# Rework of the closing RMSNorm and output stores: folded Newton constants, root taken straight from the squares, last token tile finished in column halves

A Trainium2 kernel in raw Bass, reviewed for correctness before it was run.

## The reference

~~~python
import jax, jax.numpy as jnp
from jax import lax
import numpy as np
D_MODEL = 1024
BATCH = 1
SEQ = 1024
DEPTH = 1
POOL_WIDTH = D_MODEL // 2
POOL_WINDOWS = (2, 4, 8, 16)
POOL_GROUP = POOL_WIDTH // len(POOL_WINDOWS)
LRU_WIDTH = D_MODEL - POOL_WIDTH
LRU_HEADS = 8
LRU_HEAD_DIM = LRU_WIDTH // LRU_HEADS
CONV_WIDTH = 4
LRU_C = 8.0
MIX_WIDTH = POOL_WIDTH + LRU_WIDTH
IN_WIDTH = POOL_WIDTH + 2 * LRU_WIDTH
D_FF = ((8 * D_MODEL // 3 + 255) // 256) * 256
EPS = 1e-6
kernel_name = "hymba_pool_rglru_block"
def rmsnorm(x, g):
    xf = x.astype(jnp.float32)
    y = xf * lax.rsqrt(jnp.mean(xf * xf, axis=-1, keepdims=True) + EPS)
    return (y * g.astype(jnp.float32)).astype(x.dtype)
def pool_mixer(u, pool_w, pool_scale):
    B, S, _ = u.shape
    uf = u.astype(jnp.float32)
    pos = jnp.arange(1, S + 1, dtype=jnp.float32)[None, :, None]
    outs = []
    for g, w in enumerate(POOL_WINDOWS):
        ug = uf[..., g * POOL_GROUP:(g + 1) * POOL_GROUP]
        cs = jnp.cumsum(ug, axis=1)
        lag = jnp.pad(cs[:, :S - w], ((0, 0), (w, 0), (0, 0)))
        mean = (cs - lag) / jnp.minimum(pos, float(w))
        outs.append(mean - ug)
    d = jnp.stack(outs, axis=2)
    y = jnp.einsum('bsgc,gcd->bsgd', d, pool_w.astype(jnp.float32)).reshape(B, S, POOL_WIDTH)
    return (y * pool_scale.astype(jnp.float32)).astype(u.dtype)
def causal_depthwise_conv(u, w, b):
    C = u.shape[-1]
    y = lax.conv_general_dilated(
        u, w[:, None, :].astype(u.dtype), window_strides=(1,),
        padding=[(CONV_WIDTH - 1, 0)], dimension_numbers=('NWC', 'WIO', 'NWC'),
        feature_group_count=C)
    return y + b.astype(u.dtype)
def _lin_combine(c1, c2):
    a1, b1 = c1
    a2, b2 = c2
    return a1 * a2, a2 * b1 + b2
def rg_lru(xc, w_a, b_a, w_i, b_i, lam):
    B, S, C = xc.shape
    xf = xc.astype(jnp.float32)
    xh = xf.reshape(B, S, LRU_HEADS, LRU_HEAD_DIM)
    r = jax.nn.sigmoid(jnp.einsum('bshc,hcd->bshd', xh, w_a.astype(jnp.float32)).reshape(B, S, C) + b_a.astype(jnp.float32))
    i = jax.nn.sigmoid(jnp.einsum('bshc,hcd->bshd', xh, w_i.astype(jnp.float32)).reshape(B, S, C) + b_i.astype(jnp.float32))
    log_a = -LRU_C * r * jax.nn.softplus(-lam.astype(jnp.float32))
    a = jnp.exp(log_a)
    mult = jnp.sqrt(jnp.maximum(-jnp.expm1(2.0 * log_a), 0.0))
    bterm = mult * (i * xf)
    _, h = lax.associative_scan(_lin_combine, (a, bterm), axis=1)
    return h.astype(xc.dtype)
def setup_inputs(seed: int = 0) -> dict:
    key = jax.random.key(seed)
    ks = jax.random.split(key, 24)
    f32 = jnp.float32
    def nrm(k, shape, fan_in):
        return jax.random.normal(k, shape, f32) * (fan_in ** -0.5)
    def gain(k, shape):
        return 1.0 + 0.05 * jax.random.normal(k, shape, f32)
    x = jax.random.normal(ks[0], (BATCH, SEQ, D_MODEL), f32)
    ln1_g = gain(ks[1], (DEPTH, D_MODEL))
    w_in = nrm(ks[2], (DEPTH, D_MODEL, IN_WIDTH), D_MODEL)
    pool_w = nrm(ks[3], (DEPTH, len(POOL_WINDOWS), POOL_GROUP, POOL_GROUP), POOL_GROUP)
    pool_scale = 1.0 + 0.1 * jax.random.normal(ks[4], (DEPTH, POOL_WIDTH), f32)
    conv_w = nrm(ks[5], (DEPTH, CONV_WIDTH, LRU_WIDTH), CONV_WIDTH)
    conv_b = 0.02 * jax.random.normal(ks[6], (DEPTH, LRU_WIDTH), f32)
    w_a = nrm(ks[7], (DEPTH, LRU_HEADS, LRU_HEAD_DIM, LRU_HEAD_DIM), LRU_HEAD_DIM)
    b_a = 0.02 * jax.random.normal(ks[8], (DEPTH, LRU_WIDTH), f32)
    w_i = nrm(ks[9], (DEPTH, LRU_HEADS, LRU_HEAD_DIM, LRU_HEAD_DIM), LRU_HEAD_DIM)
    b_i = 0.02 * jax.random.normal(ks[10], (DEPTH, LRU_WIDTH), f32)
    u = jax.random.uniform(ks[11], (DEPTH, LRU_WIDTH), f32, minval=0.9, maxval=0.999)
    s = u ** (1.0 / LRU_C)
    lam = jnp.log(s) - jnp.log1p(-s)
    gn_pool_g = gain(ks[12], (DEPTH, POOL_WIDTH))
    gn_lru_g = gain(ks[13], (DEPTH, LRU_WIDTH))
    w_out = nrm(ks[14], (DEPTH, MIX_WIDTH, D_MODEL), MIX_WIDTH)
    ln2_g = gain(ks[15], (DEPTH, D_MODEL))
    w_ffn_gate = nrm(ks[16], (DEPTH, D_MODEL, D_FF), D_MODEL)
    w_ffn_up = nrm(ks[17], (DEPTH, D_MODEL, D_FF), D_MODEL)
    w_ffn_down = nrm(ks[18], (DEPTH, D_FF, D_MODEL), D_FF)
    lnf_g = gain(ks[19], (D_MODEL,))
    return {"x": x, "ln1_g": ln1_g, "w_in": w_in, "pool_w": pool_w, "pool_scale": pool_scale,
            "conv_w": conv_w, "conv_b": conv_b, "w_a": w_a, "b_a": b_a, "w_i": w_i, "b_i": b_i,
            "lam": lam, "gn_pool_g": gn_pool_g, "gn_lru_g": gn_lru_g, "w_out": w_out,
            "ln2_g": ln2_g, "w_ffn_gate": w_ffn_gate, "w_ffn_up": w_ffn_up,
            "w_ffn_down": w_ffn_down, "lnf_g": lnf_g}
def reference(x, ln1_g, w_in, pool_w, pool_scale, conv_w, conv_b, w_a, b_a, w_i, b_i,
              lam, gn_pool_g, gn_lru_g, w_out, ln2_g, w_ffn_gate, w_ffn_up, w_ffn_down, lnf_g):
    h = x
    for l in range(DEPTH):
        n = rmsnorm(h, ln1_g[l])
        proj = n @ w_in[l]
        u_pool = proj[..., :POOL_WIDTH]
        u_lru = proj[..., POOL_WIDTH:POOL_WIDTH + LRU_WIDTH]
        u_gate = proj[..., POOL_WIDTH + LRU_WIDTH:]
        y_pool = pool_mixer(u_pool, pool_w[l], pool_scale[l])
        xc = causal_depthwise_conv(u_lru, conv_w[l], conv_b[l])
        y_lru = rg_lru(xc, w_a[l], b_a[l], w_i[l], b_i[l], lam[l]) * jax.nn.gelu(u_gate)
        mix = jnp.concatenate([rmsnorm(y_pool, gn_pool_g[l]), rmsnorm(y_lru, gn_lru_g[l])], axis=-1)
        h = h + mix @ w_out[l]
        n2 = rmsnorm(h, ln2_g[l])
        h = h + (jax.nn.silu(n2 @ w_ffn_gate[l]) * (n2 @ w_ffn_up[l])) @ w_ffn_down[l]
    return rmsnorm(h, lnf_g)
_drawn_inputs = setup_inputs
def setup_inputs(seed=0):
    import zlib
    import numpy as np
    out = dict(_drawn_inputs(seed))
    spreads = {}
    factors = {'b_a': 21.86, 'b_i': 8.0}
    for name, (base, spread) in spreads.items():
        noise = np.random.default_rng([zlib.crc32(name.encode()), seed]).standard_normal(out[name].shape)
        drawn = base * np.exp(spread * noise) if base else spread * noise
        out[name] = __import__('jax').numpy.asarray(drawn.astype(out[name].dtype))
    for name, factor in factors.items():
        out[name] = (out[name] * factor).astype(out[name].dtype)
    return out
~~~

## The kernel before

This version passed the check below.

Parts that the change does not touch are left out, as marked.

~~~python
from contextlib import ExitStack
import concourse.bass as bass
from concourse import mybir
F32 = mybir.dt.float32
F32R = mybir.dt.float32r
ALU = mybir.AluOpType
AX = mybir.AxisListType
ACT = mybir.ActivationFunctionType
P = 128
KIB = 1024
def hymba_pool_rglru_block(nc, x, ln1_g, w_in, pool_w, pool_scale, conv_w, conv_b, w_a, b_a, w_i, b_i,
                           lam, gn_pool_g, gn_lru_g, w_out, ln2_g, w_gate, w_up, w_down, lnf_g, out):
    S, D = x.shape[1], x.shape[2]
    HALF = S // 2
    TT = S // P
    KT = D // P
    GW = pool_w.shape[1] * pool_w.shape[2]
    GT = GW // P
    TAPS = conv_w.shape[1]
    HD = w_a.shape[2]
    F = w_gate.shape[2]
    FT = F // P
    NP = FT // 2
    KH = KT // 2
    PAD = 16
    WINDOWS = (2, 4, 8, 16)
    EPS = 1e-6
    LRU_C = 8.0
    COLS = list(range(GT, 2 * GT)) + list(range(GT)) + list(range(2 * GT, 3 * GT))
    NC_IN = len(COLS)
# ... lines 31 to 37 left out
    hid_ops = nc.dram_tensor("hid_ops", [NP, 7, P, HALF], F32, kind="Internal")
    with ExitStack() as ctx:
        BASE = (nc.sbuf_base + 255) // 256 * 256
        ctx.enter_context(nc.sbuf_tensor("arena", [P, 207 * 256], F32))
# ... lines 42 to 84 left out
        T_AT = {"T2": (T_hi23, 0, 1, 1), "T3": (T_hi23, 1, 0, 1), "T1": (T_hi14, 0, 0, 0), "T4": (T_hi14, 1, 1, 0)}
        gu_raw = [at(f"gu_raw{s}", 96 + 8 * s, [P, 2, KT, P]) for s in range(2)]
        RING = 4
        RING_AT = (184.25, 188.25, 192.25, 112)
# ... lines 89 to 111 left out
        FREE_END = [104, 106, 108, 110, 112, 114, 184.25, 186.25, 188.25]
        EARLY, STEPS = 4, 5
        RING_H = (FREE_RAW0 + FREE_END[0:1], FREE_B11[0:4] + FREE_END[1:2], FREE_B11[4:8] + FREE_END[2:3],
# ... lines 115 to 120 left out
        DN_AT = FREE_B21 + FREE_T3 + FREE_T1 + FREE_T4 + FREE_B22 + FREE_END[5:]
        DN_ORDER = [("11", k) for k in range(NP)] + [(b, k) for k in range(NP) for b in ("22", "12")] \
# ... lines 123 to 153 left out
        psum = [ctx.enter_context(nc.psum_tensor(f"bank{b}", [P, 512], F32)) for b in range(8)]
        pj, pg, pt = psum[0:4], psum[4:6], psum[6:8]
        def sem(name):
            return ctx.enter_context(nc.semaphore(name))
# ... lines 158 to 215 left out
        pool_y = sem("pool_y")
        lmul_ok = sem("lmul_ok")
        lru_y = sem("lru_y")
        ys_lo_ok, wo_lo_ok = sem("ys_lo_ok"), sem("wo_lo_ok")
        op_evac = sem("op_evac")
        nlo_b_ok = sem("nlo_b_ok")
        t_ok = sem("t_ok")
        t_lo_ok = sem("t_lo_ok")
        wsum_ok = sem("wsum_ok")
        u2_ok, u3_ok, c22_ok, c21_ok, c12_ok = (sem(n) for n in ("u2_ok", "u3_ok", "c22_ok", "c21_ok", "c12_ok"))
        hid1_ok, hid2_ok = sem("hid1_ok"), sem("hid2_ok")
        hsum_ok = sem("hsum_ok")
        h_lo_ok, d_lo_ok = sem("h_lo_ok"), sem("d_lo_ok")
        keep_ok = sem("keep_ok")
        var_a_ok, var_half_ok = sem("var_a_ok"), sem("var_half_ok")
        fin_g_ok = sem("fin_g_ok")
        dsum_ok = sem("dsum_ok")
        d_evac = sem("d_evac")
        fin_rstd_ok = sem("fin_rstd_ok")
        fin_ok = sem("fin_ok")
        vT_ok = sem("vT_ok")
        gT_ok = sem("gT_ok")
        bcast_ok = sem("bcast_ok")
        xT_ok = sem("xT_ok")
        proj_ok = sem("proj_ok")
        gates_ok = sem("gates_ok")
        poolmm_ok = sem("poolmm_ok")
        qsum_ok = sem("qsum_ok")
        ss_ok = sem("ss_ok")
        op_ok = sem("op_ok")
        f0_ok = sem("f0_ok")
# ... lines 247 to 254 left out
        NROWS = row
# ... lines 256 to 259 left out
        def heads(b):
            return slice(b * HD, (b + 1) * HD)
        def cols(c):
            return slice(c * P, (c + 1) * P)
        def half(i):
# ... lines 265 to 270 left out
        OUT = [(q, m) for q in range(2) for m in range(TT)] + [(q, m) for m in range(TT) for q in (2, 3)]
        WO_ORDER = (0, 1, 3, 2)
# ... lines 273 to 280 left out
        PRODUCTS = ("M1", "M6", "M2", "M7", "M5", "M4", "M3")
        A_OF = {"M1": "A11", "M6": "S2", "M2": "A12", "M7": "S3", "M5": "S1", "M4": "A22", "M3": "S4"}
        CHAIN = {"M1": 0, "M2": 0, "M6": 1, "M7": 1, "M4": 1, "M5": 2, "M3": 2}
        OPENS = ("M1", "M6", "M5")
        M7_BANK = 7
        SECOND = ("M1", "M2", "M6", "M7", "M5", "M4", "M3")
# ... lines 287 to 290 left out
        NE = 4 + 7 * (FT - 1)
        def gu_count(f):
            return 32 * (f // 2 + 1) - 16 * (f % 2)
        ENTRIES = [(0, a) for a in ("A11", "A12", "A21", "A22")] \
            + [(f, A_OF[pr]) for f in range(1, FT) for pr in products(f)]
        T_HI = [(t, g) for t in ("T2", "T3", "T1", "T4") for g in range(2)]
# ... lines 297 to 304 left out
        WSUMS = ("S1", "S3", "S2", "S4")
# ... lines 306 to 319 left out
        NSTEP = 7 * NP
        DSUM_AT = {}
# ... lines 322 to 324 left out
        DSUMS = [nk for s in sorted(DSUM_AT) for nk in DSUM_AT[s]]
        DIRECT = NP - 1
# ... lines 327 to 330 left out
        DSUM_OF = {"M6": "T2", "M7": "T3", "M5": "T1", "M4": "T4"}
        def dsum_count(name, k):
            return DSUMS.index((name, k)) + 1
        D_BLOCK = {"M1": "11", "M6": "11", "M2": "21", "M7": "12", "M5": "12", "M4": "11", "M3": "22"}
        H_STORE = ("A11", "S2", "A12", "S3", "S1", "A22", "S4")
        D_QUAD = {"M6": (0, 1), "M2": (0, 0), "M7": (1, 1), "M5": (1, 1), "M4": (1, 0), "M3": (0, 1)}
        TAIL_K = range(NP - 4, NP)
        ADD_AT = {NP * (PRODUCTS.index(pr) + 1) + STEPS - 1 + m: (pr, m)
                  for pr in ("M6", "M2", "M7", "M5", "M4") for m in range(4)}
        KEEP_QUADS = ((0, 1), (1, 1), (1, 0))
        KEEP_AT = {NP + STEPS - 1: 1, NP + STEPS: 1, NP + STEPS + 1: 1, NP + STEPS + 2: 2, NP + STEPS + 3: 2,
                   NP + STEPS + 4: 2, NP + STEPS + 5: 2, NP + STEPS + 6: 1}
        FIN_ORDER = [4, 5, 6, 7, 0, 1, 2, 3]
        def quad(m, th, dh):
            return h[:, 4 * th + m, 512 * dh:512 * dh + 512]
        BATCHES = ((4, 6), (6, TT), (0, 4))
        NB = len(BATCHES)
        X_ORDER = ((6, 7, 4, 5, 0, 1, 2, 3), tuple(range(KT)))
# ... lines 349 to 358 left out
        UNITS = [(0, 0), (1, 0), (2, 0), (0, 1), (1, 1), (2, 1)] + [(c, i) for c in range(3, NC_IN) for i in range(2)]
# ... lines 360 to 369 left out
        U_BY_ACT = [(c, i) for c in range(NC_IN) for i in range(2) if i == 1 or not POOL0 <= c < GATE0]
# ... lines 371 to 374 left out
        NCONST = 3 + 4 + PAD
        block = ctx.enter_context(nc.Block())
        @block.sync
        def _(sp_q):
# ... lines 379 to 384 left out
            def load_first(b, done_):
                k = slice(KH * b, KH * (b + 1))
                sp_q.dma_start(w_raw[:, 0, k], w_in_v[:, k, cols(COLS[0])]).then_inc(done_, 16)
            def load_x(t):
                sp_q.dma_start(h[:, t, :], xf[cols(t), :]).then_inc(x_in[t], 16)
            load_x(0)
            load_x(1)
# ... lines 392 to 437 left out
            sp_q.wait_ge(u_first_ok, NC_IN)
            sp_q.dma_start(g_row[:], ln2_g.to_broadcast([P, D])).then_inc(grow_in, 16)
            def load_gu(f):
                for w, view in enumerate((w_gate_v, w_up_v)):
                    sp_q.dma_start(gu_raw[f % 2][:, w], view[:, :, cols(f)]).then_inc(gu_in[f % 2], 16)
            sp_q.wait_ge(wo_hi_ok, 4)
            sp_q.wait_ge(wo_lo_ok, 4)
            load_gu(0)
            sp_q.wait_ge(op_ok, 2 * TT)
            sp_q.dma_start(gu_raw[1][:, 0], w_gate_v[:, :, cols(1)]).then_inc(gate_1_in, 16)
            sp_q.wait_ge(op_ok, 4 * TT)
            sp_q.dma_start(gu_raw[1][:, 1], w_up_v[:, :, cols(1)]).then_inc(gu_in[1], 16)
            def put(p, name, src):
                sp_q.dma_start(hid_ops[p, H_STORE.index(name)], src).then_inc(hid_out, 16)
# ... lines 452 to 463 left out
            for f in range(2, FT):
                sp_q.wait_ge(r_lo_ok, 4 if f == 2 else entry(f - 2, "M3") + 1)
                load_gu(f)
                if f % 2 == 1 and f >= 3:
                    store_first((f - 3) // 2)
                    store_second((f - 3) // 2)
            def load_h(s):
                sp_q.wait_ge(r_lo_ok, entry(FT - 2, "M3") + 1)
                sp_q.wait_ge(hid_out, 16 * 7 * (s + 1))
                sp_q.dma_start(h_raw[s][:], hid_ops[s, 0]).then_inc(h_raw_in[s], 16)
            def load_dn(lo, hi):
                for j in range(lo, hi):
                    b, k = DN_ORDER[j]
                    kh, dh = int(b[0]) - 1, int(b[1]) - 1
                    row = (2 * k + kh) * P
                    sp_q.dma_start(dn[b, k][:], w_down[0, row:row + P, 512 * dh:512 * dh + 512])\
                        .then_inc(dn_in[b, k], 16)
            for s in range(EARLY):
                load_h(s)
            for pr, lo in (("M2", 0), ("M7", 8), ("M5", 16)):
                sp_q.wait_ge(ent_ok, done(entry(FT - 1, pr)))
                load_dn(lo, lo + 8)
            store_first(NP - 1)
            sp_q.wait_ge(ent_ok, done(entry(FT - 1, "M4")))
            load_dn(24, 32)
            sp_q.wait_ge(ent_ok, NE)
            load_dn(32, 36)
            store_second(NP - 1)
            load_dn(36, len(DN_ORDER))
            sp_q.dma_start(g_row[:], lnf_g.rearrange("(o d) -> o d", o=1).to_broadcast([P, D])).then_inc(grow_in, 16)
            for j, t in enumerate(FIN_ORDER):
                if j < 4:
                    sp_q.wait_ge(fin_act_ok, j + 1)
                    sp_q.dma_start(outf[cols(t), :], h[:, t, :]).then_inc(stored, 16)
                else:
                    sp_q.wait_ge(fin_act_ok, j + 1)
                    sp_q.dma_start(outf[cols(t), 0:512], h[:, t, 0:512]).then_inc(stored, 16)
                    sp_q.wait_ge(fin_ok, j - 3)
                    sp_q.dma_start(outf[cols(t), 512:1024], h[:, t, 512:1024]).then_inc(stored, 16)
            sp_q.wait_ge(stored, 16 * (TT + 4))
        @block.gpsimd
        def _(pool):
            steps = 0
            def step(ins):
                nonlocal steps
                steps += 1
                ins.then_inc(zeroed, 1)
                pool.wait_ge(zeroed, steps)
            step(pool.memset(ident[:], 0.0))
            pool.affine_select(out=ident[:], in_=ident[:], compare_op=ALU.not_equal, fill=1.0, base=0,
                               pattern=[[-1, P]], channel_multiplier=1).then_inc(consts, 1)
            pool.memset(ones[:], 1.0).then_inc(consts, 1)
            pool.memset(ones_sq[:], 1.0).then_inc(consts, 1)
            for b in (*ub, sumA, sumB):
# ... lines 518 to 543 left out
            for n in range(2 * TT):
                g, m = n // TT, n % TT
                hi, lo = y_parts(g, m)
                pool.wait_ge(ys_hi_ok, n + 1)
                pool.tensor_tensor(lo, y[g][:, :, cols(m)], f32(hi), ALU.subtract).then_inc(ys_lo_ok, 1)
                if n == 3:
                    add_lru_squares(2)
# ... lines 551 to 561 left out
        def _(act):
# ... lines 563 to 589 left out
            def squares(n, t, scratch):
                if sq_pos(n) > 0:
                    act.wait_ge(sq_ok, sq_pos(n))
                src_ = h[:, t, :] if n < TT or n >= 2 * TT else h[:, t, :].rearrange("p (a b) -> p a b", a=KH)
                act.activation(scratch, src_, ACT.Square, accum_out=ssq[:, n:n + 1]).then_inc(sq_ok, 1)
            def norm_sqrt(n, lo, hi):
                act.wait_ge(var_ok, n)
                act.activation(sd[:, lo:hi], var[:, lo:hi], ACT.Sqrt).then_inc(sd_ok, 1)
            def x_squares(t):
                act.wait_ge(x_in[t], 16)
# ... lines 600 to 603 left out
            act.wait_ge(gT_ok, 1)
            act.copy(g_col[:], psum[2][:, 0:KT]).then_inc(g_col_ok, 1)
            act.wait_ge(g_col_ok, 1)
            split_first(1)
# ... lines 608 to 624 left out
            act.wait_ge(vT_ok, 1)
            act.copy(vec[:, 0:NROWS], psum[3][:, 0:NROWS]).then_inc(vec_ok, 1)
            for k in range(KT):
                x_hi(1, k)
            act.wait_ge(bcast_ok, 1)
            act.copy(rb[:], pg[0][:]).then_inc(rb_ok, 1)
            act.wait_ge(abs_ok, 1)
            act.activation(sp[:, 1], sp[:, 0], ACT.Exp, scale=-1.0).then_inc(exp_ok, 1)
            def evacuate(c, i):
                u = position(c, i)
# ... lines 635 to 644 left out
                if c < POOL0:
# ... lines 646 to 655 left out
                    act.activation(xc[c % 2][:, half(i)], src_, ACT.Identity,
                                   bias=v("conv_b", c), scale=v("conv_w", (TAPS - 1) * GT + c)).then_inc(u_ok, 1)
                elif c < GATE0:
                    if i == 1:
# ... lines 660 to 663 left out
            def sigmoids(j, i):
                for g, (dst, bias) in enumerate(((rg[:], "b_a"), (ig_ring[j % 2], "b_i"))):
# ... lines 666 to 669 left out
                    if i == 0 and g == 1 and j > 1:
                        act.wait_ge(scan_ok, j - 1)
                    act.activation(dst[:, half(i)], gate_bank(n)[:], ACT.Sigmoid, bias=v(bias, j)).then_inc(gate_evac, 1)
            def decay(j):
                act.wait_ge(gate_evac, 4 * j + 4)
                if j == 0:
                    act.wait_ge(decay_ok, 2)
                if j > 0:
                    act.wait_ge(ix_ok, 2 * j)
                act.activation(t2, rg[:], ACT.Tanh, scale=sp[:, 6, j:j + 1]).then_inc(t2_ok, 1)
                if j > 0:
                    act.wait_ge(scan_ok, j)
                act.activation(ag[:], rg[:], ACT.Exp, scale=sp[:, 7, j:j + 1]).then_inc(a_ok, 1)
            def root(j):
                act.wait_ge(clamp_ok, j + 1)
                act.activation(t2, t2, ACT.Sqrt).then_inc(sqrt_ok, 1)
            def pool_squares(p):
                for i in range(2):
# ... lines 688 to 707 left out
            def lru_squares(g):
# ... lines 709 to 711 left out
                dst = ssum[1] if g == 0 else ssq_next
                act.activation(dst[:], y[1][:, g, :], ACT.Square).then_inc(lsq_ok, 1)
            def split_wo(q):
                act.wait_ge(wo_in, 16 * (WO_ORDER.index(q) + 1))
# ... lines 716 to 724 left out
            def group_sqrt(g):
                act.wait_ge(var_ok, NB + g + 1)
                act.activation(gsd[:, g * TT:(g + 1) * TT], gvar[:, g * TT:(g + 1) * TT], ACT.Sqrt).then_inc(sd_ok, 1)
            def y_hi_part(n):
                if n == 0:
# ... lines 730 to 736 left out
                if g == 1:
                    act.wait_ge(op_ok, TT + m + 1)
                act.copy(y_parts(g, m)[0], y[g][:, :, cols(m)]).then_inc(ys_hi_ok, 1)
            evacuate(0, 0)
            evacuate(0, 1)
# ... lines 742 to 821 left out
            def first_half_squares(m):
                act.wait_ge(op_evac, 2 * TT + 2 * m + 1)
                if m > 0:
                    act.wait_ge(sq_ok, TT + m)
                act.activation(sq_scr[:], h[:, m, 0:512], ACT.Square, accum_out=ssq_a[:, m:m + 1]).then_inc(sq_half_ok, 1)
            def second_half_squares(m):
                act.wait_ge(op_evac, 2 * TT + 2 * m + 2)
                act.wait_ge(sq_half_ok, m + 1)
                act.activation(sq_scr[:], h[:, m, 512:1024], ACT.Square,
                               accum_out=ssq[:, TT + m:TT + m + 1]).then_inc(sq_ok, 1)
            for m in range(TT + 2):
                if m < TT:
# ... lines 834 to 899 left out
            def split_h(s):
# ... lines 901 to 906 left out
                else:
                    act.wait_ge(ent_ok, done(entry(FT - 1, "M1")) if s < EARLY else NE)
                act.copy(h_hi[s % STEPS][:], h_source(s)[:]).then_inc(h_hi_ok, 1)
            def split_dn(s):
                i, k = s // NP, s % NP
                pr = PRODUCTS[i]
                if pr in ("M1", "M2", "M3"):
                    act.wait_ge(dn_in[D_BLOCK[pr], k], 32 if pr == "M3" else 16)
                else:
                    act.wait_ge(dsum_ok, dsum_count(DSUM_OF[pr], k))
                if s < STEPS:
                    act.wait_ge(ent_ok, done(entry(FT - 1, "M6")) if s < EARLY else NE)
                act.copy(d_hi[s % STEPS][:], dn[D_BLOCK[pr], k][:]).then_inc(d_hi_ok, 1)
            def keep_m1(m):
                act.wait_ge(step_ok, NP)
                if m == 0:
                    act.wait_ge(hid_out, 16 * 7 * NP)
                act.copy(keep1[m][:], psum[m][:]).then_inc(keep1_ok, 1)
            for f in range(1, FT):
                for pr in products(f):
# ... lines 927 to 936 left out
                    if f == FT - 1 and pr == "M5":
# ... lines 938 to 942 left out
                        split_dn(3)
                        for s in range(EARLY, EARLY + 3):
                            load_h(s)
                    if pr == "M3":
                        silu2(f)
            def first_squares(m):
                act.wait_ge(d_evac, 4 + m + 1)
                act.activation(fin_sq[:, 0:512], quad(m, 0, 0), ACT.Square, accum_out=ssq_a[:, m:m + 1])\
                    .then_inc(sq_a_ok, 1)
                act.wait_ge(sq_a_ok, m + 1)
            def last_squares(m):
                act.wait_ge(d_evac, 20 + m + 1)
                act.wait_ge(sq_ok, 2 * TT + 4 + m)
                act.activation(fin_sq[:, 0:512], quad(m, 0, 1), ACT.Square,
                               accum_out=ssq[:, 2 * TT + 4 + m:2 * TT + 5 + m]).then_inc(sq_ok, 1)
            def scale_out(j):
                t = FIN_ORDER[j]
                c = slice(0, D if j < 4 else 512)
                act.wait_ge(fin_rstd_ok, 1 if j < 4 else j - 2)
                act.wait_ge(fin_g_ok, 4 + j + 1 if j < 4 else j - 3)
                act.activation(h[:, t, c], h[:, t, c], ACT.Copy, scale=rstd[:, 2 * TT + j:2 * TT + j + 1])\
                    .then_inc(fin_act_ok, 1)
            for s in range(EARLY, NSTEP):
                split_h(s)
                split_dn(s)
                if s + 3 < NSTEP:
                    load_h(s + 3)
                if s == 6 * NP:
                    act.activation(early[:], ones[:], ACT.Sqrt)
                if 0 <= s - 4 * NP - STEPS < 4:
                    first_squares(s - 4 * NP - STEPS)
                if 0 <= s - 6 * NP - STEPS - 1 < 4:
                    j = s - 6 * NP - STEPS - 1
                    act.wait_ge(d_evac, 16 + j + 1)
                    squares(2 * TT + j, FIN_ORDER[j], fin_sq[:])
            def last_sqrt(m):
                norm_sqrt(NB + 2 + TT + 2 + m, 2 * TT + 4 + m, 2 * TT + 5 + m)
            norm_sqrt(NB + 2 + TT + 1, 2 * TT, 2 * TT + 4)
            scale_out(0)
            last_squares(0)
            scale_out(1)
            last_sqrt(0)
            scale_out(2)
            last_squares(1)
            scale_out(3)
            scale_out(4)
            last_sqrt(1)
            last_squares(2)
            scale_out(5)
            last_sqrt(2)
            last_squares(3)
            scale_out(6)
            last_sqrt(3)
            scale_out(7)
        @block.vector
        def _(dve):
            steps = finished = 0
            def step(ins):
                nonlocal steps
                steps += 1
                ins.then_inc(dve_step, 1)
                dve.wait_ge(dve_step, steps)
            def rsqrt(var_, sd_, out_, tmp_, ready=None):
                step(dve.reciprocal(out_, sd_))
                if out_.shape[1] == 1:
                    step(dve.scalar_tensor_tensor(out=tmp_, in0=out_, scalar=var_, in1=out_, op0=ALU.mult, op1=ALU.mult))
                else:
                    step(dve.tensor_tensor(tmp_, out_, out_, ALU.mult))
                    step(dve.tensor_tensor(tmp_, tmp_, var_, ALU.mult))
                step(dve.tensor_scalar(tmp_, tmp_, -0.5, 1.5, ALU.mult, ALU.add))
                if ready is None:
                    step(dve.tensor_tensor(out_, out_, tmp_, ALU.mult))
                else:
                    nonlocal finished
                    finished += 1
                    dve.tensor_tensor(out_, out_, tmp_, ALU.mult).then_inc(ready, 1)
                    dve.wait_ge(ready, finished)
            def variance(lo, hi):
                dve.wait_ge(sq_ok, sq_pos(hi - 1) + 1)
                dve.tensor_scalar(var[:, lo:hi], ssq[:, lo:hi], 1.0 / D, EPS, ALU.mult, ALU.add).then_inc(var_ok, 1)
            def norm_rsqrt(n, lo, hi, ready=None):
                dve.wait_ge(sd_ok, n)
                rsqrt(var[:, lo:hi], sd[:, lo:hi], rstd[:, lo:hi], tmp[:, lo:hi], ready)
            def normalise(n):
                if n >= TT + 2:
                    dve.wait_ge(xT_ok, 2 * (n - 1))
                if n == TT:
                    dve.wait_ge(grow_in, 16)
                    dve.wait_ge(proj_ok, 2 * NC_IN)
                dve.scalar_tensor_tensor(out=xs2[n % 2][:], in0=h[:, n % TT, :], scalar=rstd[:, n:n + 1],
                                         in1=g_row[:], op0=ALU.mult, op1=ALU.mult).then_inc(xs_ok, 1)
            def x_lo(i, k):
                dve.wait_ge(n_hi_ok, x_count(i, k))
# ... lines 1036 to 1038 left out
            def x_scale(t):
                dve.tensor_scalar(xs[t - 4][:], h[:, t, :], rstd[:, t:t + 1], None, ALU.mult).then_inc(xs_ok, 1)
            def split_first(b):
                dve.wait_ge(w_hi_ok, 2 - b)
# ... lines 1043 to 1078 left out
            for t in range(4):
                dve.tensor_scalar(diag[:, cols(t)], ident[:], rstd[:, t:t + 1], None, ALU.mult).then_inc(diag_ok, 1)
            for k in range(3, KT):
                x_lo(1, k)
# ... lines 1083 to 1101 left out
            def softplus_last():
                L = vec[:, VEC["lam"]:VEC["lam"] + GT]
# ... lines 1104 to 1205 left out
            def quadrant_sums(g):
                dve.wait_ge(ssum_ok, (GT - 1) * (g + 1))
                dve.tensor_reduce(qsum[g][:], ssum[g][:].rearrange("p (n i) -> p n i", i=32), AX.X, ALU.add,
                                  apply_transpose=True).then_inc(qsum_ok, 1)
            def group_variance(g):
                dve.wait_ge(ss_ok, g + 1)
                step(dve.scalar_tensor_tensor(out=picked[:], in0=pt[g][:, 0:4 * TT].rearrange("p (m b) -> p m b", b=4),
                                              scalar=EPS * GW, in1=own[:], op0=ALU.add, op1=ALU.mult))
                dve.tensor_reduce(gvar[:, g * TT:(g + 1) * TT], picked[:], AX.X, ALU.add).then_inc(var_ok, 1)
            def group_rsqrt(g):
                dve.wait_ge(sd_ok, NB + g + 1)
                t = slice(g * TT, (g + 1) * TT)
                rsqrt(gvar[:, t], gsd[:, t], grstd[:, t], tmp[:, 0:TT])
# ... lines 1219 to 1327 left out
            def second_variance(m):
# ... lines 1329 to 1332 left out
                dve.wait_ge(var_half_ok, m + 1)
                dve.wait_ge(sq_ok, n + 1)
                dve.tensor_scalar(var[:, n:n + 1], ssq[:, n:n + 1], 1.0 / D, var_a[:, m:m + 1], ALU.mult, ALU.add)\
                    .then_inc(var_ok, 1)
            for m in range(TT + 2):
                if m < TT:
# ... lines 1339 to 1350 left out
            def weight_sums(f, names):
# ... lines 1352 to 1363 left out
                if "S4" in names:
                    if f >= 2:
                        dve.wait_ge(r_lo_ok, entry(f - 1, "M3") + 1)
                    dve.wait_ge(wsum_ok, wsum_count(f, "S2"))
                    dve.tensor_tensor(wsum["S4"][:], a12, wsum["S2"][:], ALU.subtract).then_inc(wsum_ok, 1)
# ... lines 1369 to 1418 left out
            for f in range(1, FT):
# ... lines 1420 to 1434 left out
                if f == 1:
                    dve.wait_ge(u2_ok, 1)
                    dve.tensor_tensor(u3[:], psum[M7_BANK][:], u2[:], ALU.add).then_inc(u3_ok, 1)
                else:
                    dve.tensor_tensor(u3[:], y_bank[:], m1[:], ALU.add).then_inc(u3_ok, 1)
# ... lines 1440 to 1450 left out
                if f == 1:
                    dve.tensor_tensor(m1[:], psum[M7_BANK][:], u2[:], ALU.add).then_inc(c21_ok, 1)
                else:
                    dve.tensor_tensor(m1[:], y_bank[:], m1[:], ALU.add).then_inc(c21_ok, 1)
                hidden1(f)
                if f == FT - 1:
                    split_dn(0)
                    split_dn(1)
                dve.wait_ge(ent_ok, done(entry(f, "M3")))
                dve.wait_ge(u2_ok, f)
                if f >= 2:
# ... lines 1462 to 1485 left out
            def add_keep():
# ... lines 1487 to 1489 left out
                dve.wait_ge(step_ok, NP)
                dve.tensor_tensor(quad(m, th, dh), psum[m][:], quad(m, th, dh), ALU.add).then_inc(keep_ok, 1)
            def add_down(pr, m):
                dst = quad(m, *D_QUAD[pr])
                if pr == "M3":
                    dve.wait_ge(tail_ok, m + 1)
                    dve.wait_ge(d_evac, m + 1)
                else:
                    dve.wait_ge(step_ok, NP * (PRODUCTS.index(pr) + 1))
                if pr in ("M6", "M7", "M4"):
                    dve.wait_ge(keep_ok, 3 * m + 1 + {"M6": 0, "M7": 1, "M4": 2}[pr])
                if pr == "M5":
                    dve.wait_ge(d_evac, 8 + m + 1)
                bank = psum[(4 if CHAIN[pr] == 1 else 0) + m]
                dve.tensor_tensor(dst, bank[:], dst, ALU.add).then_inc(d_evac, 1)
            def gain_first(m):
                dve.wait_ge(grow_in, 32)
                dve.wait_ge(sq_a_ok, m + 1)
                dve.tensor_tensor(quad(m, 0, 0), quad(m, 0, 0), g_row[:, 0:512], ALU.mult).then_inc(fin_g_ok, 1)
            def gain_whole(j):
                t = FIN_ORDER[j]
                dve.wait_ge(sq_ok, 2 * TT + j + 1)
                dve.tensor_tensor(h[:, t, :], h[:, t, :], g_row[:], ALU.mult).then_inc(fin_g_ok, 1)
            def last_variance(m):
                n = 2 * TT + 4 + m
                dve.wait_ge(var_a_ok, 1)
                dve.wait_ge(sq_ok, n + 1)
                dve.tensor_scalar(var[:, n:n + 1], ssq[:, n:n + 1], 1.0 / D, var_a[:, m:m + 1], ALU.mult, ALU.add)\
                    .then_inc(var_ok, 1)
            def last_scale(m):
                n = 2 * TT + 4 + m
                norm_rsqrt(NB + 2 + TT + 2 + m, n, n + 1, fin_rstd_ok)
                dve.scalar_tensor_tensor(out=quad(m, 0, 1), in0=quad(m, 0, 1), scalar=rstd[:, n:n + 1],
                                         in1=g_row[:, 512:1024], op0=ALU.mult, op1=ALU.mult).then_inc(fin_ok, 1)
            for s in range(NSTEP):
                if s >= 2:
                    split_h(s)
                    split_dn(s)
                for name, k in DSUM_AT.get(s, ()):
                    down_sum(name, k)
                if s == EARLY - 1:
                    hidden2(FT - 1)
                if s == EARLY + 1:
                    hidden_sums(NP - 1)
                for _ in range(KEEP_AT.get(s, 0)):
                    add_keep()
                if s in ADD_AT:
                    add_down(*ADD_AT[s])
                if 0 <= s - 5 * NP - STEPS < 4:
                    gain_first(s - 5 * NP - STEPS)
                if s == 5 * NP + STEPS + 4:
                    dve.wait_ge(sq_a_ok, 4)
                    dve.tensor_scalar(var_a[:, 0:4], ssq_a[:, 0:4], 1.0 / D, EPS, ALU.mult, ALU.add).then_inc(var_a_ok, 1)
                if s >= NSTEP - 3:
                    gain_whole(s - NSTEP + 3)
            variance(2 * TT, 2 * TT + 4)
            norm_rsqrt(NB + 2 + TT + 1, 2 * TT, 2 * TT + 4, fin_rstd_ok)
            gain_whole(3)
            add_down("M3", 0)
            last_variance(0)
            add_down("M3", 1)
            last_scale(0)
            last_variance(1)
            add_down("M3", 2)
            last_scale(1)
            last_variance(2)
            add_down("M3", 3)
            last_scale(2)
            last_variance(3)
            last_scale(3)
        @block.tensor
        def _(pe):
            def three_pass(bank, pairs, between=()):
                n = len(pairs)
                for k, (s_hi, s_lo, m_hi, m_lo) in enumerate(pairs):
                    pe.matmul(bank, s_lo, m_hi, start=(k == 0), stop=False)
                    pe.matmul(bank, s_hi, m_lo, start=False, stop=False)
                    ins = pe.matmul(bank, s_hi, m_hi, start=False, stop=(k == n - 1))
                    if k in between:
                        between[k]()
                return ins
            def first_transposes(t):
                pe.wait_ge(x_in[t], 16)
                for k in X_ORDER[0]:
                    if t == 0 and k == 4:
# ... lines 1575 to 1586 left out
            def transposes(n, xs):
                pe.wait_ge(xs_ok, n - 3)
                for b in range(2):
                    if n == TT:
                        pe.wait_ge(var_ok, NB + 2)
                    if n > TT:
                        pe.wait_ge(n_hi_ok, 2 * (n - 1) + b + 1)
# ... lines 1594 to 1649 left out
            def group_sums(g):
                pe.wait_ge(qsum_ok, g + 1)
                pe.matmul(pt[g][:, 0:4 * TT], add_quads[:], qsum[g][:], start=True, stop=True).then_inc(ss_ok, 1)
            def project_out(n):
                q, m = OUT[n]
# ... lines 1655 to 1670 left out
            pe.wait_ge(g_rows_in, 16)
            pe.transpose(psum[2][:, 0:KT], g_rows[:], ident[0:KT, 0:KT]).then_inc(gT_ok, 1)
            for t in range(4):
                first_transposes(t)
            project(0, 0)
            project(1, 0)
            def first_ks(lo, hi):
                for t in range(4, TT):
                    second_transposes(t, range(lo, hi))
            def vector_rows():
                pe.wait_ge(rows_in, 16 * 8)
                pe.transpose(psum[3][:, 0:NROWS], vrows[0:NROWS, :], ident[0:NROWS, 0:NROWS]).then_inc(vT_ok, 1)
            project(2, 0, {1: vector_rows, 3: lambda: first_ks(0, 2), 5: lambda: first_ks(2, 4)})
            def broadcast_roots():
                pe.wait_ge(diag_ok, 4)
                pe.matmul(pg[0][:], ones_sq[:], diag[:], start=True, stop=True).then_inc(bcast_ok, 1)
            project(0, 1, {0: lambda: first_ks(4, 5), 1: lambda: first_ks(5, 6), 2: lambda: first_ks(6, 7),
                           3: lambda: first_ks(7, 8), 4: broadcast_roots})
# ... lines 1689 to 1700 left out
            for n in range(4 * TT):
# ... lines 1702 to 1705 left out
                if q == 2 and m >= 2:
                    transposes(TT + m - 2, xs2)
            def product(bank, pairs, opens, closes):
                n = len(pairs)
                for j, (s_hi, s_lo, m_hi, m_lo) in enumerate(pairs):
# ... lines 1711 to 1723 left out
            B_OF = {"M1": "B11", "M6": "T2", "M2": "B21", "M7": "T3", "M5": "T1", "M4": "T4", "M3": "B22"}
            def gate_up_product(f, pr):
# ... lines 1726 to 1760 left out
                product(product_bank(f, pr)[:], [(*weight_tile(n, k), *b_block(B_OF[pr], k))
                                                 for k in range(KH)], opens(f, pr),
                        pr in ("M2", "M4", "M3")).then_inc(ent_ok, 1)
            for t in range(2):
                if t == 1:
# ... lines 1766 to 1791 left out
            for i, pr in enumerate(PRODUCTS):
                set_ = 4 if CHAIN[pr] == 1 else 0
                for k in range(NP):
# ... lines 1795 to 1799 left out
                    for m in range(4):
                        if k == 0:
                            if pr == "M1":
                                if m == 3:
                                    pe.wait_ge(silu1_ok, FT)
                                else:
                                    pe.wait_ge(hid2_ok, FT - 1)
                            if pr == "M6" and m < 2:
                                if m == 0:
                                    pe.wait_ge(c21_ok, FT - 1)
                                else:
                                    pe.wait_ge(c12_ok, FT - 1)
                            if pr == "M2":
                                pe.wait_ge(keep_ok, 3 * (m + 1))
                            if pr in ("M7", "M5", "M4", "M3"):
                                pe.wait_ge(d_evac, {"M7": 0, "M5": 4, "M4": 8, "M3": 12}[pr] + m + 1)
                        ins = product(psum[set_ + m][:], [down_pair(s, m)], pr in OPENS and k == 0,
                                      pr in ("M2", "M4") and k == NP - 1)
                    ins.then_inc(step_ok, 1)
            for m in range(4):
                product(psum[m][:], [down_pair(6 * NP + k, m) for k in TAIL_K], False, True).then_inc(tail_ok, 1)
_INS = ["x", "ln1_g", "w_in", "pool_w", "pool_scale", "conv_w", "conv_b", "w_a", "b_a", "w_i", "b_i", "lam",
        "gn_pool_g", "gn_lru_g", "w_out", "ln2_g", "w_ffn_gate", "w_ffn_up", "w_ffn_down", "lnf_g"]
def kernel(**inputs):
    import numpy as np
    import concourse.bacc as bacc
    from concourse.bass_utils import run_bass_kernel_spmd
    nc = bacc.Bacc("TRN2", target_bir_lowering=False, num_devices=1)
    arrays, args = {}, []
    for name in _INS:
        a = np.ascontiguousarray(inputs[name])
        arrays[f"in_{name}"] = a
        args.append(nc.dram_tensor(f"in_{name}", a.shape, mybir.dt.from_np(a.dtype), kind="ExternalInput").ap())
    shape = inputs["x"].shape
    args.append(nc.dram_tensor("out_dram", shape, F32, kind="ExternalOutput").ap())
    hymba_pool_rglru_block(nc, *args)
    r = run_bass_kernel_spmd(nc, [arrays], core_ids=[0])
    return r.results[0]["out_dram"]
~~~

## The change

The change shortens the serial tail after the last down-projection product. ScalarE scales the final gain row by -0.5 in advance, so the Newton step for the reciprocal root becomes one `(t - 3) * r` instruction. ScalarE also takes each late root directly from the sum of squares, with the other half's variance as bias. The last token tile is multiplied, added, squared and summed in two 256-column halves so that PE, VectorE and ScalarE overlap. The output stores are reordered, and ScalarE issues one of them.

~~~diff
--- before.py
+++ after.py
@@ -227,8 +227,9 @@
         hsum_ok = sem("hsum_ok")
         h_lo_ok, d_lo_ok = sem("h_lo_ok"), sem("d_lo_ok")
         keep_ok = sem("keep_ok")
         var_a_ok, var_half_ok = sem("var_a_ok"), sem("var_half_ok")
+        sq_c_ok, g_scaled_ok = sem("sq_c_ok"), sem("g_scaled_ok")
         fin_g_ok = sem("fin_g_ok")
         dsum_ok = sem("dsum_ok")
         d_evac = sem("d_evac")
         fin_rstd_ok = sem("fin_rstd_ok")
@@ -490,17 +491,34 @@
             load_dn(32, 36)
             store_second(NP - 1)
             load_dn(36, len(DN_ORDER))
             sp_q.dma_start(g_row[:], lnf_g.rearrange("(o d) -> o d", o=1).to_broadcast([P, D])).then_inc(grow_in, 16)
-            for j, t in enumerate(FIN_ORDER):
-                if j < 4:
+            def store_whole(j):
+                t = FIN_ORDER[j]
+                if j == 3:
+                    sp_q.wait_ge(fin_ok, 1)
+                else:
                     sp_q.wait_ge(fin_act_ok, j + 1)
-                    sp_q.dma_start(outf[cols(t), :], h[:, t, :]).then_inc(stored, 16)
-                else:
-                    sp_q.wait_ge(fin_act_ok, j + 1)
-                    sp_q.dma_start(outf[cols(t), 0:512], h[:, t, 0:512]).then_inc(stored, 16)
-                    sp_q.wait_ge(fin_ok, j - 3)
-                    sp_q.dma_start(outf[cols(t), 512:1024], h[:, t, 512:1024]).then_inc(stored, 16)
+                sp_q.dma_start(outf[cols(t), :], h[:, t, :]).then_inc(stored, 16)
+            def store_left(j):
+                t = FIN_ORDER[j]
+                sp_q.wait_ge(fin_act_ok, j)
+                sp_q.dma_start(outf[cols(t), 0:512], h[:, t, 0:512]).then_inc(stored, 16)
+            def store_right(j):
+                t = FIN_ORDER[j]
+                sp_q.wait_ge(fin_ok, j - 2)
+                sp_q.dma_start(outf[cols(t), 512:1024], h[:, t, 512:1024]).then_inc(stored, 16)
+            store_whole(0)
+            store_whole(3)
+            store_whole(1)
+            store_whole(2)
+            store_right(4)
+            store_left(4)
+            store_left(5)
+            store_right(5)
+            store_left(6)
+            store_right(6)
+            store_right(7)
             sp_q.wait_ge(stored, 16 * (TT + 4))
         @block.gpsimd
         def _(pool):
             steps = 0
@@ -954,8 +972,25 @@
                 act.wait_ge(d_evac, 20 + m + 1)
                 act.wait_ge(sq_ok, 2 * TT + 4 + m)
                 act.activation(fin_sq[:, 0:512], quad(m, 0, 1), ACT.Square,
                                accum_out=ssq[:, 2 * TT + 4 + m:2 * TT + 5 + m]).then_inc(sq_ok, 1)
+            def last_tile_squares(b):
+                act.wait_ge(d_evac, 24 + b)
+                if b == 0:
+                    act.wait_ge(sq_ok, 2 * TT + 4 + 3)
+                    act.activation(fin_sq[:, 0:256], quad(3, 0, 1)[:, 0:256], ACT.Square, accum_out=ssq_a[:, 4:5])\
+                        .then_inc(sq_c_ok, 1)
+                else:
+                    act.wait_ge(sq_c_ok, 1)
+                    act.activation(fin_sq[:, 256:512], quad(3, 0, 1)[:, 256:512], ACT.Square,
+                                   accum_out=ssq[:, 3 * TT - 1:3 * TT]).then_inc(sq_ok, 1)
+            def last_sqrt(m):
+                n = 2 * TT + 4 + m
+                other = m if m < 3 else 4
+                act.wait_ge(sq_ok, n + 1)
+                act.wait_ge(var_a_ok, 1 if m < 3 else 2)
+                act.activation(sd[:, n:n + 1], ssq[:, n:n + 1], ACT.Sqrt, scale=1.0 / D, bias=var_a[:, other:other + 1])\
+                    .then_inc(sd_ok, 1)
             def scale_out(j):
                 t = FIN_ORDER[j]
                 c = slice(0, D if j < 4 else 512)
                 act.wait_ge(fin_rstd_ok, 1 if j < 4 else j - 2)
@@ -966,35 +1001,39 @@
                 split_h(s)
                 split_dn(s)
                 if s + 3 < NSTEP:
                     load_h(s + 3)
+                if s == 4 * NP:
+                    act.wait_ge(grow_in, 32)
+                    act.activation(g_row[:], g_row[:], ACT.Copy, scale=-0.5).then_inc(g_scaled_ok, 1)
                 if s == 6 * NP:
                     act.activation(early[:], ones[:], ACT.Sqrt)
                 if 0 <= s - 4 * NP - STEPS < 4:
                     first_squares(s - 4 * NP - STEPS)
                 if 0 <= s - 6 * NP - STEPS - 1 < 4:
                     j = s - 6 * NP - STEPS - 1
                     act.wait_ge(d_evac, 16 + j + 1)
                     squares(2 * TT + j, FIN_ORDER[j], fin_sq[:])
-            def last_sqrt(m):
-                norm_sqrt(NB + 2 + TT + 2 + m, 2 * TT + 4 + m, 2 * TT + 5 + m)
             norm_sqrt(NB + 2 + TT + 1, 2 * TT, 2 * TT + 4)
             scale_out(0)
+            scale_out(1)
             last_squares(0)
-            scale_out(1)
             last_sqrt(0)
             scale_out(2)
             last_squares(1)
-            scale_out(3)
+            last_sqrt(1)
             scale_out(4)
-            last_sqrt(1)
+            scale_out(5)
             last_squares(2)
-            scale_out(5)
             last_sqrt(2)
-            last_squares(3)
+            last_tile_squares(0)
             scale_out(6)
+            last_tile_squares(1)
             last_sqrt(3)
             scale_out(7)
+            act.wait_ge(fin_act_ok, 7)
+            t = FIN_ORDER[7]
+            act.dma_start(outf[cols(t), 0:512], h[:, t, 0:512]).then_inc(stored, 16)
         @block.vector
         def _(dve):
             steps = finished = 0
             def step(ins):
@@ -1502,26 +1541,56 @@
                     dve.wait_ge(d_evac, 8 + m + 1)
                 bank = psum[(4 if CHAIN[pr] == 1 else 0) + m]
                 dve.tensor_tensor(dst, bank[:], dst, ALU.add).then_inc(d_evac, 1)
             def gain_first(m):
-                dve.wait_ge(grow_in, 32)
+                dve.wait_ge(g_scaled_ok, 1)
                 dve.wait_ge(sq_a_ok, m + 1)
                 dve.tensor_tensor(quad(m, 0, 0), quad(m, 0, 0), g_row[:, 0:512], ALU.mult).then_inc(fin_g_ok, 1)
             def gain_whole(j):
                 t = FIN_ORDER[j]
                 dve.wait_ge(sq_ok, 2 * TT + j + 1)
                 dve.tensor_tensor(h[:, t, :], h[:, t, :], g_row[:], ALU.mult).then_inc(fin_g_ok, 1)
+            def add_last(b):
+                c = slice(256 * b, 256 * b + 256)
+                dve.wait_ge(tail_ok, 4 + b)
+                dve.wait_ge(d_evac, 4)
+                dve.tensor_tensor(quad(3, 0, 1)[:, c], psum[3][:, c], quad(3, 0, 1)[:, c], ALU.add).then_inc(d_evac, 1)
             def last_variance(m):
                 n = 2 * TT + 4 + m
+                other = m if m < 3 else 4
+                dve.wait_ge(var_a_ok, 1 if m < 3 else 2)
+                dve.wait_ge(sq_ok, n + 1)
+                step(dve.tensor_scalar(var[:, n:n + 1], ssq[:, n:n + 1], 1.0 / D, var_a[:, other:other + 1], ALU.mult, ALU.add))
+            def last_tile_other():
                 dve.wait_ge(var_a_ok, 1)
-                dve.wait_ge(sq_ok, n + 1)
-                dve.tensor_scalar(var[:, n:n + 1], ssq[:, n:n + 1], 1.0 / D, var_a[:, m:m + 1], ALU.mult, ALU.add)\
-                    .then_inc(var_ok, 1)
+                dve.wait_ge(sq_c_ok, 1)
+                dve.tensor_scalar(var_a[:, 4:5], ssq_a[:, 4:5], 1.0 / D, var_a[:, 3:4], ALU.mult, ALU.add)\
+                    .then_inc(var_a_ok, 1)
+            def end_rsqrt(n, lo, hi):
+                nonlocal finished
+                r, va, t = rstd[:, lo:hi], var[:, lo:hi], tmp[:, lo:hi]
+                dve.wait_ge(sd_ok, n)
+                step(dve.reciprocal(r, sd[:, lo:hi]))
+                if hi - lo == 1:
+                    step(dve.scalar_tensor_tensor(out=t, in0=r, scalar=va, in1=r, op0=ALU.mult, op1=ALU.mult))
+                else:
+                    step(dve.tensor_tensor(t, r, r, ALU.mult))
+                    step(dve.tensor_tensor(t, t, va, ALU.mult))
+                finished += 1
+                dve.scalar_tensor_tensor(out=r, in0=t, scalar=-3.0, in1=r, op0=ALU.add, op1=ALU.mult)\
+                    .then_inc(fin_rstd_ok, 1)
+                dve.wait_ge(fin_rstd_ok, finished)
+            def last_root(m):
+                n = 2 * TT + 4 + m
+                end_rsqrt(NB + 2 + TT + 2 + m, n, n + 1)
             def last_scale(m):
                 n = 2 * TT + 4 + m
-                norm_rsqrt(NB + 2 + TT + 2 + m, n, n + 1, fin_rstd_ok)
                 dve.scalar_tensor_tensor(out=quad(m, 0, 1), in0=quad(m, 0, 1), scalar=rstd[:, n:n + 1],
                                          in1=g_row[:, 512:1024], op0=ALU.mult, op1=ALU.mult).then_inc(fin_ok, 1)
+            def scale_whole(j):
+                t, n = FIN_ORDER[j], 2 * TT + j
+                dve.scalar_tensor_tensor(out=h[:, t, :], in0=h[:, t, :], scalar=rstd[:, n:n + 1], in1=g_row[:],
+                                         op0=ALU.mult, op1=ALU.mult).then_inc(fin_ok, 1)
             for s in range(NSTEP):
                 if s >= 2:
                     split_h(s)
                     split_dn(s)
@@ -1542,21 +1611,27 @@
                     dve.tensor_scalar(var_a[:, 0:4], ssq_a[:, 0:4], 1.0 / D, EPS, ALU.mult, ALU.add).then_inc(var_a_ok, 1)
                 if s >= NSTEP - 3:
                     gain_whole(s - NSTEP + 3)
             variance(2 * TT, 2 * TT + 4)
-            norm_rsqrt(NB + 2 + TT + 1, 2 * TT, 2 * TT + 4, fin_rstd_ok)
-            gain_whole(3)
+            end_rsqrt(NB + 2 + TT + 1, 2 * TT, 2 * TT + 4)
+            scale_whole(3)
             add_down("M3", 0)
             last_variance(0)
+            last_root(0)
             add_down("M3", 1)
             last_scale(0)
             last_variance(1)
+            last_root(1)
             add_down("M3", 2)
             last_scale(1)
+            add_last(0)
             last_variance(2)
-            add_down("M3", 3)
+            last_root(2)
+            last_tile_other()
+            add_last(1)
             last_scale(2)
             last_variance(3)
+            last_root(3)
             last_scale(3)
         @block.tensor
         def _(pe):
             def three_pass(bank, pairs, between=()):
@@ -1815,10 +1890,16 @@
                                 pe.wait_ge(d_evac, {"M7": 0, "M5": 4, "M4": 8, "M3": 12}[pr] + m + 1)
                         ins = product(psum[set_ + m][:], [down_pair(s, m)], pr in OPENS and k == 0,
                                       pr in ("M2", "M4") and k == NP - 1)
                     ins.then_inc(step_ok, 1)
-            for m in range(4):
+            for m in range(3):
                 product(psum[m][:], [down_pair(6 * NP + k, m) for k in TAIL_K], False, True).then_inc(tail_ok, 1)
+            def half_pair(s, c):
+                j = s % STEPS
+                return h_hi[j][:, cols(3)], h_lo[j][:, cols(3)], d_hi[j][:, c], d_lo[j][:, c]
+            for b in range(2):
+                c = slice(256 * b, 256 * b + 256)
+                product(psum[3][:, c], [half_pair(6 * NP + k, c) for k in TAIL_K], False, True).then_inc(tail_ok, 1)
 _INS = ["x", "ln1_g", "w_in", "pool_w", "pool_scale", "conv_w", "conv_b", "w_a", "b_a", "w_i", "b_i", "lam",
         "gn_pool_g", "gn_lru_g", "w_out", "ln2_g", "w_ffn_gate", "w_ffn_up", "w_ffn_down", "lnf_g"]
 def kernel(**inputs):
     import numpy as np
~~~

## The check

The check is the build for the chip, then a run in the instruction-level simulator with its race detector on. The run must end, and the outputs must be finite and agree with the reference within bounds. The ways it can end:

A. it passes
B. a data race: two accesses to the same memory (SBUF, PSUM or DRAM) that nothing orders, a PSUM bank conflict among them
C. a semaphore race: a wait that different increments can meet, or an increment or clear that is not ordered with a wait and can change what the wait sees
D. deadlock or hang: instructions wait on each other for ever, whether the build finds the cycle, the simulator stops, or the run times out
E. NaN or inf turns up in an output or on the way
F. wrong values: finite, but they differ from the reference by more than the check allows
G. a read of memory that was never written or still holds another tile's data, or an access out of bounds
H. the build refuses the kernel: no space, an operand or instruction that the hardware rules do not allow, or a check of the builder such as low-precision accumulation
I. the chip stops the program with an error

## The review, before the run

Sizes: TT=8, NP=11, NSTEP=77, STEPS=5, NB=3.

**PSUM bank 3 (least trusted).** The old tail gave each `m` its own bank, so VectorE read bank m while PE wrote bank m+1. The new loop runs `product(psum[3][:, c], ...)` for b=0 and then b=1, with no PE wait between them. Of PE's progress `add_last(0)` waits only for `tail_ok` 4, which the b=0 product raises, and then reads `psum[3][:, 0:256]`. PE is by then issuing the twelve b=1 matmuls into `psum[3][:, 256:512]`.
- The columns are disjoint, but the bank and all four quadrants are the same.
- The Trainium skill's PSUM page says a TensorE write and a VectorE access to one bank and quadrant collide even at disjoint columns, and that guarding must be by bank.
- No semaphore orders the b=1 writes against this read. Only `add_last(1)` waits for `tail_ok` 5.
- Timing does not separate them. At `tail_ok` 3 VectorE still has `add_down("M3", 2)` and `last_scale(1)` to run, which is roughly one half-product of PE time. Overlapping the two is the purpose of the split.

**Accumulation in that bank.** M5 opened all 512 columns and M3 adds with start false, so the written-bits are set for both halves. The b=0 product closes with stop before b=1 continues. That is harmless on the chip. `half_pair` takes `cols(3)` and matching slices of `d_hi` and `d_lo`. Tail slots 73 to 76 map to 3, 4, 0, 1 and are not refilled.

**Semaphore counts.**
- `tail_ok`: 3 + 2 = 5; waits are 1, 2, 3, 4, 5.
- `d_evac`: 20 + 3 + 2 = 25; `last_tile_squares` waits 24 and 25.
- `sq_ok`: `last_squares(0..2)` reach 2·TT+7 and the second half reaches 2·TT+8. `last_sqrt(3)` and `last_variance(3)` wait for 2·TT+8.
- `sd_ok`: still one increment per root, so `NB + 2 + TT + 2 + m` matches.
- `fin_rstd_ok`: 5 increments; `scale_out` waits 1, 2, 3, 4, 5.
- `fin_act_ok`: order 0, 1, 2, 4, 5, 6, 7. `store_left(j)` waits j and ScalarE's store waits 7.
- `fin_ok`: `scale_whole(3)` makes 1 and `last_scale(m)` makes m+2; `store_right` waits j-2.
- `stored`: 4 whole, 4 right, 3 left and 1 from ScalarE give 12, matching `16 * (TT + 4)`.

**Deadlock.** ScalarE at s=44 waits `grow_in` 32. SP issues that load right after the `"21"` weights that M2 needed by step 32, so it is not stuck behind ScalarE. Walking the tail on both engines, every ScalarE wait is met by an earlier VectorE instruction and the reverse holds too. `sq_c_ok` is raised before `scale_out(6)`, so `last_tile_other` proceeds.

**SBUF hazards.**
- `g_row`: rewritten by ScalarE after `grow_in` 32. VectorE first reads it in `gain_first` behind `g_scaled_ok`; its later reads follow in program order.
- `ssq_a[:, 4:5]` and `var_a[:, 4:5]`: the second norm indexes both by m up to 7, so they fit. The reuse is ordered by `d_evac` 24 and `sq_c_ok`.
- `fin_sq`: the first half waits for `last_squares(2)` through `sq_ok` 2·TT+7.
- `h` tile 7: `variance` waits for its squares before `scale_whole(3)` writes it.
- `var[:, n]`: now private to VectorE and ordered by `step`.

**Numerics.** `(r²v - 3)·r` is -2 times the Newton result and the gain carries -0.5, so the product is right. All four users of the final `g_row` read the scaled row, and every late rstd comes from `end_rsqrt`. For tile 3, `ssq/D + var_a[4]` covers both right quarters, the left half and EPS once.

**Build.** Two more semaphores are created, and the total is partly hidden. `outf` must be in scope for ScalarE.

The counts, order and arithmetic close; the shared bank does not.

A 0.33, B 0.56, C 0.02, D 0.01, E 0.01, F 0.02, G 0.01, H 0.03, I 0.01

Forecast: B

## The result

The version failed with a data race.

~~~text
PsumBankConflict: PSUM bank conflict (core 0): DVE READ(bank3) and the earlier PE WRITE(bank3) both use PSUM bank 3, partitions 0-31, and nothing orders them: the earlier instruction is PE instruction #3945 and engine DVE is only synchronized with PE instructions through #3933. Two engines may not access one 2048-byte PSUM bank within the same 32-partition quadrant at the same time, reads included and whether or not their bytes overlap (here partitions 0-127 on PE and 0-127 on DVE): the bank is one single-ported RAM per partition and the hardware does not arbitrate. On trn2 the NEFF runs to completion and NRT reports TRAINIUM_NC_ERROR_TYPE_PSUM_COLLISION (NRT_EXEC_COMPLETED_WITH_ERR, code 1004), a colliding read can return corrupted data and a colliding Activation or DVE write is mostly dropped; measured for every pairing of a PE write, an Activation read or write and a DVE read or write in one block, clean across quadrants and across banks. Order the two with a semaphore wait, or put them on different banks. (neuron-cc's scheduler fences such pairs, in a pass concourse does not run; Tile serializes the accesses to each PSUM bank.)
Prior Instruction I-9353 :  PE Matmult out=[dt.float32@bank3_set+256:[[512, 128], [1, 256]]] in=[dt.float32r@d_hi1_161_set+256:[[512, 128], [1, 256]], dt.float32r@h_hi1_151_set+384:[[512, 128], [1, 128]]] start_tensor_calc=False stop_tensor_calc=True tile_size=(128, 128) tile_position=(0, 0)  update:S[tail_ok]++1
Current Instruction I-4694 : DVE TensorTensor wait:S[d_evac]>=4 out=[dt.float32@h_49_set+3584:[[8192, 128], [1, 256]]] in=[dt.float32@bank3_set:[[512, 128], [1, 256]], dt.float32@h_49_set+3584:[[8192, 128], [1, 256]]] op=AluOpType.add  update:S[d_evac]++1
~~~

## The repair

A later version passed the same check. Against the failing version:

~~~diff
--- before.py
+++ after.py
@@ -1546,20 +1546,24 @@
                 dve.wait_ge(sq_a_ok, m + 1)
                 dve.tensor_tensor(quad(m, 0, 0), quad(m, 0, 0), g_row[:, 0:512], ALU.mult).then_inc(fin_g_ok, 1)
             def gain_whole(j):
                 t = FIN_ORDER[j]
                 dve.wait_ge(sq_ok, 2 * TT + j + 1)
                 dve.tensor_tensor(h[:, t, :], h[:, t, :], g_row[:], ALU.mult).then_inc(fin_g_ok, 1)
             def add_last(b):
                 c = slice(256 * b, 256 * b + 256)
                 dve.wait_ge(tail_ok, 4 + b)
-                dve.wait_ge(d_evac, 4)
-                dve.tensor_tensor(quad(3, 0, 1)[:, c], psum[3][:, c], quad(3, 0, 1)[:, c], ALU.add).then_inc(d_evac, 1)
+                if b == 0:
+                    dve.wait_ge(d_evac, 4)
+                    dve.tensor_tensor(quad(3, 0, 1), psum[3][:], quad(3, 0, 1), ALU.add).then_inc(d_evac, 1)
+                else:
+                    dve.wait_ge(d_evac, 24)
+                    dve.tensor_tensor(quad(3, 0, 1)[:, c], psum[7][:, c], quad(3, 0, 1)[:, c], ALU.add).then_inc(d_evac, 1)
             def last_variance(m):
                 n = 2 * TT + 4 + m
                 other = m if m < 3 else 4
                 dve.wait_ge(var_a_ok, 1 if m < 3 else 2)
                 dve.wait_ge(sq_ok, n + 1)
                 step(dve.tensor_scalar(var[:, n:n + 1], ssq[:, n:n + 1], 1.0 / D, var_a[:, other:other + 1], ALU.mult, ALU.add))
             def last_tile_other():
                 dve.wait_ge(var_a_ok, 1)
                 dve.wait_ge(sq_c_ok, 1)
@@ -1892,19 +1896,22 @@
                                       pr in ("M2", "M4") and k == NP - 1)
                     ins.then_inc(step_ok, 1)
             for m in range(3):
                 product(psum[m][:], [down_pair(6 * NP + k, m) for k in TAIL_K], False, True).then_inc(tail_ok, 1)
             def half_pair(s, c):
                 j = s % STEPS
                 return h_hi[j][:, cols(3)], h_lo[j][:, cols(3)], d_hi[j][:, c], d_lo[j][:, c]
             for b in range(2):
                 c = slice(256 * b, 256 * b + 256)
-                product(psum[3][:, c], [half_pair(6 * NP + k, c) for k in TAIL_K], False, True).then_inc(tail_ok, 1)
+                if b == 1:
+                    pe.wait_ge(d_evac, 20)
+                product(psum[7 if b else 3][:, c], [half_pair(6 * NP + k, c) for k in TAIL_K], b == 1, True)\
+                    .then_inc(tail_ok, 1)
 _INS = ["x", "ln1_g", "w_in", "pool_w", "pool_scale", "conv_w", "conv_b", "w_a", "b_a", "w_i", "b_i", "lam",
         "gn_pool_g", "gn_lru_g", "w_out", "ln2_g", "w_ffn_gate", "w_ffn_up", "w_ffn_down", "lnf_g"]
 def kernel(**inputs):
     import numpy as np
     import concourse.bacc as bacc
     from concourse.bass_utils import run_bass_kernel_spmd
     nc = bacc.Bacc("TRN2", target_bir_lowering=False, num_devices=1)
     arrays, args = {}, []
     for name in _INS:
~~~

## Which parts matter

Each of these was run through the same check:

- only the part of the repair at lines 1555 to 1556 (from `dve.wait_ge(d_evac, 4)`) of the failing version: failed with a data race, as before
- only the part of the repair at lines 1901 to 1901 (from `product(psum[3][:, c], [half_pair(6 * NP + k, c) for k in TAIL_K], Fal`) of the failing version: gave wrong values ("output 0 (1, 1024, 1024): relative error 5.731e-02 (under 2e-2 is asked for); farthest at (0, 438, 1013): 0.6748896241188049 for 2.1012587547302246")

## Why

The fault is that nothing orders two engines' accesses to PSUM bank 3. The change finishes tile 3 in two column halves, both in that bank, with no PE wait between them:

`product(psum[3][:, c], [half_pair(6 * NP + k, c) for k in TAIL_K], False, True).then_inc(tail_ok, 1)`

VectorE's `add_last(0)` is allowed to start after the first half alone: `dve.wait_ge(tail_ok, 4 + b)` is a wait for 4 when b is 0. It then reads `psum[3][:, c]` for columns 0 to 255, while PE may be writing columns 256 to 511 of the same bank for b=1. Before the change, the reader of bank 3 waited until the whole of that bank's product was done.

The message fits this by count.
- The current instruction reads 256 elements from the start of bank 3 and writes `h` at offset 3584. That is 3·1024 + 512, so the left half of `quad(3, 0, 1)`: `add_last(0)`.
- The prior instruction writes bank 3 at +256, 256 wide, with stop set, and increments `tail_ok`. Its operands are in slot 1, and step 76 mod 5 is 1. It is the last matmul of the b=1 product.
- VectorE is ordered behind PE only through #3933, and the conflict is with #3945. The gap of 12 is four pairs of `TAIL_K` at three matmuls each, if `product` issues three per pair as `three_pass` does; part of its body is left out. So #3933 would be the end of the b=0 product, and the twelve after it are unordered with the read.

The other wait on the VectorE side, `dve.wait_ge(d_evac, 4)`, counts VectorE's own adds and says nothing about PE's b=1 matmuls. `add_last(1)` is not the problem, because it waits for `tail_ok` 5, after PE's last write.

The PE part of the repair removes the conflict. The b=1 product goes to `psum[7 if b else 3]` and opens its own group with `b == 1`. Run alone, this part fails only with wrong values and shows no race.

Those values are explained by the VectorE code left unchanged. It still adds `psum[3][:, c]` for the right quarter, which holds the earlier M5 and M3 sums but not the last four steps, now in bank 7. The farthest element, (0, 438, 1013), lies in tile 3 (rows 384 to 511) and in columns 768 to 1023, exactly that quarter.

The VectorE part restores the sum. `add_last(0)` adds all 512 columns of bank 3, and `add_last(1)` adds bank 7 onto the right quarter after `dve.wait_ge(d_evac, 24)`. Count 24 is 20 earlier adds, three from `add_down("M3", ...)` and `add_last(0)` itself, so the second add follows the first. Run alone, this part still fails with the race, since PE still writes bank 3.

`pe.wait_ge(d_evac, 20)` orders the reuse of bank 7 after `add_down("M4", 3)`, its last reader. Whether waits in the left-out lines already imply that order is not settled; dropping this wait was not run.

The repair is a cure: reader and writer are on different banks. The gain scaling, the roots from the sums of squares and the new store order are unchanged in the repaired version, which passed, so they are not at fault. A PE wait on `d_evac` 24 before b=1, keeping bank 3, should also order the pair but would give up the overlap of that add with the b=1 matmuls; not run.

## On a chip

Yes, whenever the read and the b=1 writes overlap in time. The Trainium skill's PSUM page reports that a TensorE write and a VectorE read on one bank and quadrant raise `PSUM_COLLISION` even at disjoint columns, with status 1004 and mostly wrong data for the reader. No chip run of this kernel is shown, so how often they would overlap is not settled.

## The review in hindsight

The review was right, and one step decided it: it treated the bank, not the columns, as the unit to be ordered. It then looked for any semaphore between the b=1 matmuls and `add_last(0)` and found only the wait for `tail_ok` 4. Its figure of twelve b=1 matmuls matches the gap between #3933 and #3945.

One point is weaker. The line "Timing does not separate them" rests on a rough estimate of VectorE and PE time that the review does not derive. It was not needed, because the tool's complaint is that "nothing orders them". With the missing order already established, a 0.33 chance of passing was too high.

The remark that the `g_row` load comes "right after the `"21"` weights" depends on the end of `DN_ORDER`, which is among the left-out lines. It is an inference, though a sound one: `D_BLOCK` gives M2 the block `"21"`, and the printed part of `DN_ORDER` names only `"11"`, `"22"` and `"12"`. It did not affect the forecast.

## What to carry to other kernels

When a product is split so that its first part can be drained while the second is still computed, check whether both parts share a PSUM bank and quadrant. Disjoint columns do not help, and correct semaphore counts do not either: the drain must wait for the last write to the bank, the second part must wait for the drain, or the second part needs another bank or quadrant. If a part moves to another bank, wait for that bank's last reader, open a new group there, and, where the old bank still holds part of the sum, change the reader to add both the old partial sum and the new one. Moving only the writer here removed the race and left wrong values.
